# A change to a kernel

A Trainium2 kernel in Tile for eight cores. Each change is traced through the code before it is run; then its result is given, and at the end why.

## The inputs

From the reference program:

~~~python
D_MODEL = 1024
BATCH = 1
SEQ = 256
DEPTH = 1
N_MEM = 256
DA_HEADS = 4
DA_HEAD_DIM = 64
DA_V_DIM = 2 * DA_HEAD_DIM
DA_WIDTH = DA_HEADS * 2 * DA_HEAD_DIM
ROPE_THETA = 10000.0
Q_BLOCK = 128
SSM_WIDTH = 512
SSM_GROUP = 16
SSM_GROUPS = SSM_WIDTH // SSM_GROUP
SSM_STATE = 64
X_HEADS = 4
X_HEAD_DIM = D_MODEL // X_HEADS
N_EXPERTS = 32
TOP_K = 4
D_FF = D_MODEL
SWIGLU_LIMIT = 7.0
SWIGLU_ALPHA = 1.702
MOE_BLOCK = 256
EPS = 1e-6
IN_WIDTH = 3 * DA_WIDTH + SSM_WIDTH + 2 * D_MODEL
IN_SPLITS = (DA_WIDTH, 2 * DA_WIDTH, 3 * DA_WIDTH, 3 * DA_WIDTH + SSM_WIDTH, 3 * DA_WIDTH + SSM_WIDTH + D_MODEL)
kernel_name = 'hybrid_diffattn_s5_moe_encoder_layer'
~~~

The reference program's inputs, by name, type and shape, before any split over the cores:

~~~text
x: bfloat16 [1, 256, 1024]
mem: bfloat16 [1, 256, 1024]
norm_mix_g: bfloat16 [1, 1024]
w_in: bfloat16 [1, 1024, 4096]
lambda_q1: bfloat16 [1, 64]
lambda_k1: bfloat16 [1, 64]
lambda_q2: bfloat16 [1, 64]
lambda_k2: bfloat16 [1, 64]
subln_g: bfloat16 [1, 128]
ssm_a_re: bfloat16 [1, 2, 32, 64]
ssm_a_im: bfloat16 [1, 2, 32, 64]
ssm_log_dt: bfloat16 [1, 2, 32]
ssm_b_re: bfloat16 [1, 2, 32, 64, 16]
ssm_b_im: bfloat16 [1, 2, 32, 64, 16]
ssm_c_re: bfloat16 [1, 2, 32, 16, 64]
ssm_c_im: bfloat16 [1, 2, 32, 16, 64]
ssm_d: bfloat16 [1, 512]
w_glu: bfloat16 [1, 512, 1024]
w_branch_attn: bfloat16 [1, 512, 1024]
w_branch_ssm: bfloat16 [1, 512, 1024]
w_mix_out: bfloat16 [1, 1024, 1024]
norm_cross_g: bfloat16 [1, 1024]
norm_mem_g: bfloat16 [1, 1024]
w_xq: bfloat16 [1, 1024, 1024]
w_xkv: bfloat16 [1, 1024, 2048]
w_xo: bfloat16 [1, 1024, 1024]
norm_ffn_g: bfloat16 [1, 1024]
w_router: bfloat16 [1, 1024, 32]
b_router: bfloat16 [1, 32]
w_e1: bfloat16 [1, 32, 1024, 2048]
b_e1: bfloat16 [1, 32, 2048]
w_e2: bfloat16 [1, 32, 1024, 1024]
b_e2: bfloat16 [1, 32, 1024]
norm_final_g: bfloat16 [1024]
~~~

## The kernel

This version passes the check below. Parts that the changes do not touch are left out, as marked.

~~~python
import math
import numpy as np
from concourse import mybir
import concourse.bass as bass
ACT = mybir.ActivationFunctionType
ALU = mybir.AluOpType
AX = mybir.AxisListType
BF = mybir.dt.bfloat16
F16 = mybir.dt.float16
F32 = mybir.dt.float32
I32 = mybir.dt.int32
ALL8 = ("core_a", "core_b", "hbm")
CAP = 64
RING = 28
OUTSTANDING = 4
NB = ((0, 768), (768, 1024))
def input_shard_spec():
    return {
        "ssm_a_re": (None, None, ALL8, None),
        "ssm_a_im": (None, None, ALL8, None),
        "ssm_log_dt": (None, None, ALL8),
        "ssm_b_re": (None, None, ALL8, None, None),
# ... lines 23 to 39 left out
def kernel(tc, ins, outs):
    nc = tc.nc
    V, S, G, T, D = nc.vector, nc.scalar, nc.gpsimd, nc.tensor, nc.sync
    groups = [list(range(8))]
# ... lines 44 to 49 left out
    with contextlib.ExitStack() as st:
        K = st.enter_context(tc.sbuf_pool(name="K", bufs=1))
# ... lines 52 to 55 left out
        SM = st.enter_context(tc.sbuf_pool(name="SM", bufs=1))
        RG = st.enter_context(tc.sbuf_pool(name="RG", bufs=RING))
        PS = st.enter_context(tc.psum_pool(name="PS", bufs=8))
        def t2(shape, dt, name):
            return P2.tile(shape, dt, name=name, tag="k2")
        def t1(shape, dt, name):
            return P1.tile(shape, dt, name=name, tag="k1")
        def t5(shape, dt, name):
            return P5.tile(shape, dt, name=name, tag="k5")
        def t4(shape, dt, name):
            return P4.tile(shape, dt, name=name, tag="k4")
        def ring(shape, dt, name):
            return RG.tile(shape, dt, name=name, tag="ring")
        def ps(shape, dt, name):
            return PS.tile(shape, dt, name=name, tag="ps")
        def keep(shape, dt, name):
            return K.tile(shape, dt, name=name)
        def small(name, n=4):
            return SM.tile([128, n], F32, name=name)
        ET = mybir.EngineType
# ... lines 76 to 83 left out
        head_s = pid_s // 2
        mhalf = keep([128, 8], F32, "mhalf")
        V.memset(mhalf[:], -0.5)
        vecs = SM.tile([32, 128], BF, name="vecs")
        vecs2 = SM.tile([32, 128], BF, name="vecs2")
        V.memset(vecs[:], 0.0)
        V.memset(vecs2[:], 0.0)
        ones32 = keep([128, 128], F32, "ones32")
        V.memset(ones32[:], 1.0)
        cpi2 = small("cpi2", 1)
        V.memset(cpi2[:], math.pi / 2)
        BX = t2([128, 2, 4, 4, 16], F16, "BX")
        V.memset(BX[:], 0.0)
        CL = t2([128, 3, 4, 4, 16], F16, "CL")
        V.memset(CL[:], 0.0)
        warm = small("warm", 1)
        S.activation(warm[:], mhalf[:, 0:1], ACT.Exp)
        ldt = SM.tile([4, 2], BF, name="ldt")
        id32 = keep([128, 128], F32, "id32")
        G.dma_start(ldt[:], ins["ssm_log_dt"][0].rearrange("d (g s) -> (d g) s", s=2))
        G.dma_start(vecs[4:8, :], ins["ssm_a_re"][0].rearrange("d (g s) p -> (d g) (s p)", s=2))
        G.dma_start(vecs[8:12, :], ins["ssm_a_im"][0].rearrange("d (g s) p -> (d g) (s p)", s=2))
        G.dma_start(vecs[16:24, :], ins["norm_mix_g"][0].rearrange("(k p) -> k p", p=128))
        G.affine_select(id32[:], ones32[:], pattern=[[1, 128]], compare_op=ALU.is_equal, fill=0.0, base=0, channel_multiplier=-1)
        iot = keep([128, 256], F32, "iot")
        G.iota(iot[:], pattern=[[1, 256]], base=0, channel_multiplier=0, allow_small_or_imprecise_dtypes=True)
        G.dma_start(vecs2[3:4, 0:64], ins["ssm_d"][:, :])
        G.dma_start(vecs2[2:3, :], ins["subln_g"][:, :])
# ... lines 112 to 114 left out
        head = pid // 2
        half = pid % 2
        spread = t5([32, 2, 128], F16, "spread")
        quarter = id32[0:32, 0:32].unsqueeze(1)
        V.tensor_copy(spread[:, 0, :].rearrange("p (a r) -> p a r", a=4), quarter.to_broadcast([32, 4, 32]))
        for a_, sign in ((0, -1.0), (1, 1.0)):
            V.tensor_scalar(spread[:, 1, :].rearrange("p (a r) -> p a r", a=4)[:, a_::2, :], quarter.to_broadcast([32, 2, 32]), sign, None, ALU.mult)
        w_in = ins["w_in"]
        def cols(dst, src, c0, n):
            D.dma_start(dst, src[0, :, bass.ds(c0, n)].rearrange("(k p) c -> p k c", p=128))
        wA = ring([128, 2048], BF, "wA")
        wu = wA[:, 0:512].rearrange("p (k c) -> p k c", k=8)
# ... lines 127 to 133 left out
        bre = SM.tile([128, 4, 16], BF, name="bre")
        bim = SM.tile([128, 4, 16], BF, name="bim")
# ... lines 136 to 139 left out
        cre = SM.tile([64, 2, 64], BF, name="cre")
        cim = SM.tile([64, 2, 64], BF, name="cim")
# ... lines 142 to 148 left out
        cols(wgs, w_in, pid_s * 128 + 3072, 128)
        wD = t2([128, 8, 128], BF, "wD")
        wglu, wbs = wD[0:64], wD[64:128]
        for i in range(2):
            D.dma_start(wglu[:, :, 64 * i:64 * i + 64],
                        ins["w_glu"][0, :, bass.ds(pid_s * 64 + 512 * (1 - i), 64)].rearrange("(r p) c -> p r c", p=64))
        wxk = ring([128, 8, 256], BF, "wxk")
        cols(wxk[:], ins["w_xkv"], head_s * 256, 256)
# ... lines 157 to 161 left out
        D.dma_start(wmix[:], ins["w_mix_out"][0].rearrange("(r p i) c -> p r (i c)", p=64, i=2))
        wxo = t2([128, 8, 128], BF, "wxo")[:]
        wxq = ring([128, 8, 256], BF, "wxq")
        D.dma_start(wxq[:], ins["w_xq"][0].rearrange("(k p) c -> p k c", p=128))
        D.dma_start(wxo.rearrange("p (h i) c -> p h (i c)", i=2), ins["w_xo"][0].rearrange("(h p i) c -> p h (i c)", h=4, i=2))
        ech = []
        chunk = {}
        def stream(dst, src):
            d_ = D.dma_start(dst, src)
            ahead = 8 if len(ech) >= 92 else OUTSTANDING
            if len(ech) >= ahead:
                tc.add_manual_dep(d_.ins, ech[-ahead].ins.name,
                                  mybir.DependencyInfo(mybir.DependencyClass.Sync, mybir.DependencyReason.DATA), reason="pace")
            ech.append(d_)
        gown = keep([128, 128], BF, "gown")
        grow = SM.tile([1, 128], BF, name="grow")
        for e in range(4):
            for k in range(8):
                if (e, k) == (1, 0):
                    for (c0, c1), o_ in zip(NB, (0, 768)):
                        w_ = (c1 - c0) // 8
                        D.dma_start(grow[:, c0 // 8:c1 // 8], ins["norm_final_g"][bass.ds(pid_s * w_ + o_, w_)].unsqueeze(0))
                t = ring([128, 2, 1024], BF, "ech")
                for u in range(2):
                    stream(t[:, u, :], ins["w_e1"][0, e, 128 * k:128 * k + 128, 1024 * u:1024 * u + 1024])
                chunk[e, 1, k] = t
        for blk in range(4):
            for pr in range(2):
                pair = (2 * pr, 2 * pr + 1)
                for e in pair:
                    chunk[e, 2, blk] = ring([128, 8, 256], BF, "ech")
                for u in range(2):
                    for e in pair:
                        for f0, f1 in ((4, 6), (6, 8)) if (e, u, blk) == (3, 1, 3) else ((4 * u, 4 * u + 4),):
                            stream(chunk[e, 2, blk][:, f0:f1, :],
                                   ins["w_e2"][0, e, 128 * f0:128 * f1, 256 * blk:256 * blk + 256].rearrange("(f p) d -> p f d", p=128))
        OA = keep([128, 8, 128], F16, "OA")
        YX = keep([128, 8, 256], F16, "YX")
        YG, OS, XO = YX[0:64], YX[64:128], YX
        MH = keep([128, 2064], F32, "MH")
        MG = [MH[0:64, 0:1024].bitcast(F16).rearrange("p (r t) -> p r t", r=8), YX[0:64]]
        HC = MH[:, 1024:1536].bitcast(F16).rearrange("p (r t) -> p r t", r=8)
        HS = MH[:, 2048:2064].rearrange("p (r t) -> p r t", r=8)
        T6f = MH[:, 0:1296].rearrange("p (r t) -> p r t", r=8)
        T6 = T6f.bitcast(F16)
        idb = keep([128, 128], BF, "idb")
        V.tensor_copy(idb[:], id32[:])
        id16 = keep([128, 128], F16, "id16")
        V.tensor_copy(id16[:], id32[:])
        perm = keep([128, 128], F16, "perm")
        V.tensor_copy(perm[:].rearrange("p (c t r) -> p c t r", c=2, t=2),
                      id32[:].rearrange("p (c t r) -> p c t r", c=2, t=2)[:, :, ::-1, :])
        def rms_a(ss, n, width, name):
            a = small(name + "_a", n)
            V.tensor_scalar(a[:], ss, 1.0 / width, 1e-6, ALU.mult, ALU.add)
            r = small(name + "_r", n)
            return a, r
        def rms(ss, n, width, name):
            a, r = rms_a(ss, n, width, name)
            G.tensor_tensor(r[:], a[:], mhalf[:, 0:n], ALU.pow)
            return r
        vp = ps([128, 32], BF, "vp")
        vT = SM.tile([128, 32], F32, name="vT")
        xss = small("xss", 2)
        jk0 = t2([128, 1024], BF, "jk0")
        jk1 = t2([128, 1024], BF, "jk1")
        V.tensor_tensor_reduce(jk1[:], x[:, 0, :], x[:, 0, :], 1.0, 0.0, ALU.mult, ALU.add, xss[:, 0:1])
        V.tensor_copy(vecs[0:4, :].rearrange("r (s p) -> r s p", s=2), ldt[:].unsqueeze(2).to_broadcast([4, 2, 64]))
        T.transpose(vp[:], vecs[:], idb[0:32, 0:32])
        S.activation(jk0[:], x[:, 1, :], ACT.Square, accum_out=xss[:, 1:2])
        V.tensor_copy(vT[:], vp[:])
        dt4 = small("dt4")
        S.activation(dt4[:], vT[:, 0:4], ACT.Exp)
        xr = rms(xss[:], 2, 1024.0, "hn")
        xown = t5([128, 2, 128], BF, "xown")
        G.tensor_copy(xown[:], x[:, :, bass.ds(pid * 128, 128)])
        G.dma_start(vecs2[8:16, :], ins["norm_mem_g"][0].rearrange("(k p) -> k p", p=128))
        G.dma_start(vecs2[0:1, :], ins["norm_cross_g"][:, :])
        G.dma_start(vecs2[1:2, :], ins["norm_ffn_g"][:, :])
        are, aim = vT[:, 4:8], vT[:, 8:12]
# ... lines 242 to 246 left out
        MAGIC = 12582912.0
# ... lines 248 to 251 left out
        cs1 = SM.tile([128, 2, 4], F32, name="cs1")
# ... lines 253 to 255 left out
        rnd = t4([128, 4, 256], F32, "rnd")
        rc = t2([128, 4, 256], F16, "rc")
        rs = t2([128, 4, 256], F16, "rs")
        for j in (2, 3):
            G.tensor_scalar(ph[:, j, :], iot[:], turn[:, j:j + 1], None, ALU.mult)
            G.tensor_scalar(rnd[:, j, :], ph[:, j, :], MAGIC, MAGIC, ALU.add, ALU.subtract)
            G.tensor_tensor(rnd[:, j, :], ph[:, j, :], rnd[:, j, :], ALU.subtract)
        def transposes(src, idn, dt, name):
            pp_ = []
            for q in range(2):
                p = ps([128, 4, 256], dt, name + "_p")
                for kk in range(4):
                    for j in range(2):
                        k = 4 * q + kk
                        T.transpose(p[:, kk, 128 * j:128 * j + 128], src[:, j, 128 * k:128 * k + 128], idn[:])
                pp_.append(p)
            return pp_
        def evac(hT, pp_, gcol, ks, on_dve):
            for k in ks:
                g = gcol[:, k:k + 1]
                p = pp_[k // 4][:, k % 4, :]
                if on_dve:
                    V.tensor_scalar(hT[:, k, :], p, g, None, ALU.mult)
                else:
                    S.activation(hT[:, k, :], p, ACT.Copy, scale=g)
        def warmers(n):
            wp = ps([128, 512], F32, "wp")
            for _ in range(n):
                T.matmul(wp[:], idb[:], iot[:].bitcast(BF), start=True, stop=True)
        def mm8(out, lhs, rhs, n=8):
            for k in range(n):
                T.matmul(out, lhs(k), rhs(k), start=(k == 0), stop=(k == n - 1))
        hnT = t4([128, 8, 256], F16, "hnT")
        xp_ = transposes(x, idb, BF, "x")
        evac(hnT, xp_, vT[:, 16:24], (0, 1, 4), True)
        rdg = t1([128, 2, 128], F32, "rdg")
        for j in range(2):
            V.tensor_scalar(rdg[:, j, :], id32[:], xr[:, j:j + 1], None, ALU.mult)
        evac(hnT, xp_, vT[:, 16:24], (5, 6), True)
        evac(hnT, xp_, vT[:, 16:24], (2, 3, 7), False)
        warmers(4)
        rbp = ps([128, 256], F32, "rbp")
        T.matmul(rbp[:], ones32[:], rdg[:].rearrange("p j t -> p (j t)"), start=True, stop=True)
        RB = SM.tile([128, 256], F32, name="RB")
        S.activation(RB[:], rbp[:], ACT.Copy)
        up = ps([64, 256], F32, "up")
        mm8(up[:], lambda k: wu[:, k, :], lambda k: hnT[:, k, :])
        for j in range(2):
            V.tensor_scalar(ph[:, j, :], iot[:], turn[:, j:j + 1], None, ALU.mult)
# ... lines 305 to 319 left out
        V.tensor_tensor(ci[:], tC[:], den[:], ALU.mult)
        crb = cr[:].unsqueeze(2).to_broadcast([128, 4, 16])
        cib = ci[:].unsqueeze(2).to_broadcast([128, 4, 16])
        u1, u2, u3, u4 = [t5([128, 4, 16], F32, "u%d" % i) for i in range(4)]
        V.tensor_tensor(u1[:], crb, bre[:], ALU.mult)
        V.tensor_tensor(u2[:], cib, bim[:], ALU.mult)
        V.tensor_tensor(u3[:], crb, bim[:], ALU.mult)
        V.tensor_tensor(u4[:], cib, bre[:], ALU.mult)
        for g in range(4):
            gp, g2 = g // 2, g % 2
            sl = slice(64 * g2, 64 * g2 + 64)
            dst = BX[:].rearrange("q c (d a) g h -> q c d a g h", d=2)
            uu = [t[:].rearrange("q (d a) h -> q d a h", d=2) for t in (u1, u2, u3, u4)]
            V.tensor_tensor(dst[sl, 0, :, gp, g, :], uu[0][sl, :, gp, :], uu[1][sl, :, gp, :], ALU.subtract)
            V.tensor_tensor(dst[sl, 1, :, gp, g, :], uu[2][sl, :, gp, :], uu[3][sl, :, gp, :], ALU.add)
        kp = ps([128, 2, 256], F32, "kp")
        mm8(kp[:, 0, :], lambda k: wk[:, k, :], lambda k: hnT[:, k, :])
        bbp = ps([64, 8, 128], F16, "bbp")
        for i in range(8):
            T.transpose(bbp[:, i, :], BX[:, i // 4, i % 4, :, :].rearrange("q g h -> q (g h)"), id16[:])
        BB = t2([64, 8, 128], F16, "BB")
        BBv, bbv = [t[:].rearrange("q (c d a) n -> q d c (a n)", c=2, d=2) for t in (BB, bbp)]
        S.activation(BBv[:, 0], bbv[:, 0], ACT.Copy)
        uT = t5([64, 256], F16, "uT")
        V.tensor_tensor(uT[:], up[:], RB[0:64, :], ALU.mult)
        bu = [t2([128, 4, 256], F16, "bu%d" % c) for c in range(2)]
        bps = {}
        def b_of(d):
            for c in range(2):
                bp = ps([128, 2, 256], F32, "bp")
                for gp in range(2):
                    T.matmul(bp[:, gp, :], BB[:, c * 4 + d * 2 + gp, :], uT[:], start=True, stop=True)
                bps[d, c] = bp
        b_of(0)
# ... lines 354 to 360 left out
        b_of(1)
        mm8(kp[:, 1, :], lambda k: wq[:, k, :], lambda k: hnT[:, k, :])
        vp_ = ps([128, 2, 128], F32, "vp_")
        for j in range(2):
            mm8(vp_[:, j, :], lambda k: hnT[:, k, 128 * j:128 * j + 128], lambda k: wv[:, k, :])
        rtp = ps([128, 2, 256], F32, "rtp")
        for c in range(2):
            T.matmul(rtp[:, c, :], spread[:, c, :], rope32[:, c, :], start=True, stop=True)
        S.activation(ph[:, 2:4, :], rnd[:, 2:4, :], ACT.Abs)
        rope = t2([128, 2, 256], F16, "rope")
        S.activation(rope[:], rtp[:], ACT.Copy)
        S.activation(rs[:, 2:4, :], rnd[:, 2:4, :], ACT.Sin, scale=-tw)
        S.activation(rc[:, 2:4, :], ph[:, 2:4, :], ACT.Sin, bias=cpi2[:], scale=-tw)
        for c in range(2):
            S.activation(bu[c][:, 2:4, :], bps[1, c][:], ACT.Copy)
        ropeR = t2([128, 2, 256], F32, "ropeR")
        for i in range(2):
            G.tensor_tensor(ropeR[:, i, :], rope[:, i, :], RB[:], ALU.mult)
        own_q = bass.ds(half * 128, 128)
        kqa = [t5([128, n], F16, "kqa") for n in (256, 128)]
        kqb = [t5([128, n], F16, "kqb") for n in (256, 128)]
        S.activation(kqa[0][:], kp[:, 0, :], ACT.Copy)
        S.activation(kqa[1][:], kp[:, 1, own_q], ACT.Copy)
# ... lines 384 to 389 left out
        for i, c0 in enumerate((0, 256)):
            n = 256 - 128 * i
            T.matmul(kqp[:, c0:c0 + n], perm[:], kqa[i][:], start=True, stop=True)
            S.activation(kqb[i][:], kqp[:, c0:c0 + n], ACT.Copy)
        def rope_apply(i, sl, n, name):
            a, b = [t1([128, n], F32, name + "_ab") for _ in range(2)]
            o = t5([128, n], F16, name)
            G.tensor_tensor(a[:], kqa[i][:], ropeR[:, 0, sl], ALU.mult)
            G.tensor_tensor(b[:], kqb[i][:], ropeR[:, 1, sl], ALU.mult)
            G.tensor_tensor(o[:], a[:], b[:], ALU.add)
            return o
        for g in range(4):
            gp, g2 = g // 2, g % 2
            sl = slice(64 * g2, 64 * g2 + 64)
            dst = CL[:].rearrange("q v (d a) g h -> q v d a g h", d=2)
            cs_ = cp[:].rearrange("q c (d a h) -> q c d a h", d=2, a=2)
            S.activation(dst[sl, 0, :, gp, g, :], cs_[sl, 0, :, gp, :], ACT.Copy)
            S.activation(dst[sl, 1:3, :, gp, g, :], cs_[sl, :, :, gp, :], ACT.Copy, scale=-1.0)
        S.activation(warm[:], rc[:, 2, 0:1], ACT.Tanh)
        vt = t5([128, 2, 128], F16, "vt")
        for j in range(2):
            S.activation(vt[:, j, :], vp_[:, j, :], ACT.Copy, scale=xr[:, j:j + 1])
        mss = small("mss", 2)
        for j in range(2):
            jk = t2([128, 1024], BF, "jkm")
            S.activation(jk[:], mem[:, j, :], ACT.Square, accum_out=mss[:, j:j + 1])
        zri = t4([128, 2, 4, 256], F16, "zri")
        zr, zi = zri[:, 0], zri[:, 1]
# ... lines 418 to 420 left out
        def ssm_in(d):
            sl = slice(2 * d, 2 * d + 2)
            m1, m2, m3, m4 = ms[d]
            V.tensor_tensor(m1[:], rc[:, sl, :], bu[0][:, sl, :], ALU.mult)
            V.tensor_tensor(m2[:], rs[:, sl, :], bu[1][:, sl, :], ALU.mult)
            V.tensor_tensor(m1[:], m1[:], m2[:], ALU.add)
            E4 = G if d == 1 else V
            E4.tensor_tensor(m4[:], rs[:, sl, :], bu[0][:, sl, :], ALU.mult)
            V.tensor_tensor(m3[:], rc[:, sl, :], bu[1][:, sl, :], ALU.mult)
            V.tensor_tensor(m3[:], m3[:], m4[:], ALU.subtract)
        def ssm_scan(d):
            m1, m2, m3, m4 = ms[d]
            for src, z in ((m1, zr), (m3, zi)):
                for gp in range(2):
                    j = 2 * d + gp
                    i_, o_ = src[:, gp, :], z[:, j, :]
                    if d == 1:
                        i_, o_ = i_[:, ::-1], o_[:, ::-1]
                    V.tensor_tensor_scan(o_, mag[:, j:j + 1].to_broadcast([128, 256]), i_, 0.0, ALU.mult, ALU.add)
        def ssm_out(d):
            nonlocal n_left
            sl = slice(2 * d, 2 * d + 2)
            for i, (a, z, v) in enumerate(((rc, zr, 0), (rs, zi, 1), (rc, zi, 2), (rs, zr, 2))):
                pr = ms[d][i]
                V.tensor_tensor(pr[:], a[:, sl, :], z[:, sl, :], ALU.mult)
                for gp in range(2):
                    n_left -= 1
                    T.matmul(yp[:], CL[:, v, 2 * d + gp, :, :].rearrange("q g h -> q (g h)"), pr[:, gp, :],
                             start=(n_left == 15), stop=(n_left == 0))
        ssm_in(0)
        ssm_scan(0)
        ssm_in(1)
        kT = rope_apply(0, slice(0, 256), 256, "kT")
        qT = rope_apply(1, own_q, 128, "qT")
        vT2 = SM.tile([128, 32], F32, name="vT2")
        V.tensor_copy(vT2[:], vp2[:])
        dg = t5([64, 64], F16, "dg")
        V.tensor_scalar(dg[:], id32[0:64, 0:64], vT2[0:64, 3:4], None, ALU.mult)
        lq = SM.tile([64, 2], F32, name="lq")
        V.tensor_tensor(lq[:], vT2[0:64, 16:18], vT2[0:64, 18:20], ALU.mult)
        ssm_out(0)
        T.matmul(yp[:], dg[:], uT[:], start=False, stop=False)
        lsp = ps([128, 2], F32, "lsp")
        T.matmul(lsp[:], ones32[0:64, :], lq[:], start=True, stop=True)
        sps = []
        for c in range(2):
            sp = ps([128, 256], F32, "sp")
            T.matmul(sp[:], qT[64 * c:64 * c + 64, :], kT[64 * c:64 * c + 64, :], start=True, stop=True)
            sps.append(sp)
        mx = small("mx", 2)
        Z = small("Z", 2)
        Pc = [t5([128, 256], F16, "Pc%d" % c) for c in range(2)]
        ssm_scan(1)
        warmers(3)
        ssm_out(1)
        def paired(out, lhs, rhs, n):
            for k in range(n):
                for i in range(2):
                    T.matmul(out[64 * i:64 * i + 64, :], lhs(k)[:, i::2], rhs(k), start=(k == 0), stop=(k == n - 1))
        def gate_of(w, name):
            p = ps([128, 256], F32, name + "_p")
            paired(p, lambda k: w[:, k, :], lambda k: hnT[:, k, :], 8)
            return p
        gap = gate_of(wga, "ga")
        gsp = gate_of(wgs, "gs")
        warmers(6)
        sg = [t1([128, 256], F32, n) for n in ("tga", "tgs")]
        with tc.collective(replica_groups=groups, shared_outs=[t[:] for t in (OA, YX, MH)], sems=8) as cc:
            sem = list(cc.sems)
            def gather(i, dst, src):
                cc.remote_dma_broadcast_einops(dst, src, remote_sem=sem[i], repeat="R p f -> S p R f")
                cc.wait_inc(sem[i], 16, acquire=[dst])
            for c in range(2):
                V.reduce_max(mx[:, c:c + 1], sps[c][:], AX.X)
            V.tensor_scalar(mx[:], mx[:], -0.125, None, ALU.mult)
            y2 = t1([64, 256], F32, "y2")
            S.activation(y2[:], yp[:], ACT.Square, scale=math.sqrt(0.044715))
            V.scalar_tensor_tensor(y2[:], y2[:], 1.0, yp[:], ALU.add, ALU.mult)
            def exp_of(c):
                S.activation(Pc[c][:], sps[c][:], ACT.Exp, bias=mx[:, c:c + 1], scale=0.125, accum_out=Z[:, c:c + 1])
            exp_of(0)
            S.activation(y2[:], y2[:], ACT.Tanh, scale=math.sqrt(2.0 / math.pi))
            gy = t5([64, 256], F16, "gy")
            V.scalar_tensor_tensor(gy[:], y2[:], 1.0, yp[:], ALU.add, ALU.mult)
            gather(1, YG, gy[:])
            exp_of(1)
            ls = small("ls", 2)
            S.activation(ls[:], lsp[:], ACT.Exp)
            nlam = small("nlam", 1)
            V.tensor_scalar(nlam[:], ls[:, 1:2], ls[:, 0:1], -0.2, ALU.subtract, ALU.add)
            mn = t4([128, 2, 1024], F16, "mn")
            V.reciprocal(Z[:], Z[:])
            V.tensor_tensor(Z[:, 1:2], Z[:, 1:2], nlam[:], ALU.mult)
            w1 = t1([128, 256], F32, "w1")
            V.tensor_scalar(w1[:], Pc[0][:], Z[:, 0:1], None, ALU.mult)
            wa = t5([128, 256], F16, "wa")
            V.scalar_tensor_tensor(wa[:], Pc[1][:], Z[:, 1:2], w1[:], ALU.mult, ALU.add)
            mr = rms(mss[:], 2, 1024.0, "mn")
            S.activation(mn[:, 0, :], mem[:, 0, :], ACT.Copy, scale=mr[:, 0:1])
            wtp = ps([128, 2, 128], F16, "wtp")
            for j in range(2):
                T.transpose(wtp[:, j, :], wa[:, 128 * j:128 * j + 128], id16[:])
            wT = t5([128, 2, 128], F16, "wT")
            V.tensor_copy(wT[:], wtp[:])
            warmers(2)
# ... lines 526 to 528 left out
            for j in range(2):
                T.matmul(op[:], wT[:, j, :], vt[:, j, :], start=(j == 0), stop=(j == 1))
            ojunk = t5([128, 128], F32, "ojunk")
            oss = small("oss", 1)
            S.activation(ojunk[:], op[:], ACT.Square, accum_out=oss[:])
            for th in sg:
                S.activation(th[:], th[:], ACT.Tanh, scale=0.5)
            V.tensor_scalar(mn[:, 1, :], mem[:, 1, :], mr[:, 1:2], None, ALU.mult)
            orr = rms(oss[:], 1, 128.0, "or")
            on = t5([128, 128], F16, "on")
            V.tensor_scalar(on[:], op[:], orr[:, 0:1], 0.4, ALU.mult, ALU.mult)
            glp = ps([128, 256], F32, "glp")
            mm8(glp[:], lambda k: wglu[:, k, :], lambda k: YG[:, k, :])
            gth = t1([128, 256], F32, "gth")
            S.activation(gth[64:128], glp[0:64], ACT.Tanh, scale=0.25)
            osT = t5([128, 256], F16, "osT")
            otp = ps([128, 128], F16, "otp")
            T.transpose(otp[:], on[:], id16[:])
            oT = t5([128, 128], F16, "oT")
            V.scalar_tensor_tensor(osT[64:128], gth[64:128], 1.0, glp[64:128], ALU.add, ALU.mult)
            gather(2, OS, osT[64:128])
            V.tensor_scalar(oT[:], otp[:], vT2[:, 2:3], None, ALU.mult)
            gather(0, OA[:], oT[:])
            mnT = t4([128, 8, 256], F16, "mnT")
            mp_ = transposes(mn, id16, F16, "mn")
            evac(mnT, mp_, vT2[:, 8:16], (0, 2, 4, 6), True)
            evac(mnT, mp_, vT2[:, 8:16], (1, 3, 5, 7), False)
            xkT = SM.tile([128, 2, 256], F16, name="xkT")
            for m in range(2):
                p = ps([128, 256], F32, "xkp")
                mm8(p[:], lambda k: wxk[:, k, 128 * m:128 * m + 128], lambda k: mnT[:, k, :])
                S.activation(xkT[:, m, :], p[:], ACT.Copy)
            bap = ps([128, 256], F32, "bap")
            paired(bap, lambda h: wba[:, h, :], lambda h: OA[:, 2 * h:2 * h + 2, :], 4)
            V.scalar_tensor_tensor(sg[0][:], sg[0][:], 1.0, bap[:], ALU.add, ALU.mult)
            bsp = ps([128, 256], F32, "bsp")
            paired(bsp, lambda k: wbs[:, k, :], lambda k: OS[:, k, :], 8)
            V.scalar_tensor_tensor(sg[1][:], sg[1][:], 1.0, bsp[:], ALU.add, ALU.mult)
            mg_ = t5([128, 256], F16, "mg_")
            V.scalar_tensor_tensor(mg_[:], sg[1][:], 0.125, sg[0][:], ALU.mult, ALU.add)
            for i in range(2):
                cc.remote_dma_broadcast_einops(MG[i], mg_[64 * i:64 * i + 64, :], remote_sem=sem[3], repeat="R p f -> S p R f")
            cc.wait_inc(sem[3], 32, acquire=MG)
            xv = SM.tile([128, 2, 256], F16, name="xv")
            for j in range(2):
                p = ps([128, 256], F32, "xvp")
                mm8(p[:], lambda k: mnT[:, k, 128 * j:128 * j + 128], lambda k: wxv[:, k, :])
                S.activation(xv[:, j, :], p[:], ACT.Copy)
            warmers(5)
            tri = keep([128, 128], F16, "tri")
            G.affine_select(tri[:], ones32[:], pattern=[[1, 128]], compare_op=ALU.is_gt, fill=0.0, base=0, channel_multiplier=-1)
            ones16 = keep([128, 128], F16, "ones16")
            G.memset(ones16[:], 1.0)
            onesb = keep([128, 1], BF, "onesb")
            G.memset(onesb[:], 1.0)
            wr = SM.tile([128, 32], BF, name="wr")
            G.dma_start(wr[:], ins["w_router"][0])
            brt = SM.tile([128, 32], BF, name="brt")
            G.dma_start(brt[:], ins["b_router"][0:1, :].to_broadcast([128, 32]))
            be1 = SM.tile([16, 4, 128], BF, name="be1")
            G.dma_start(be1[:], ins["b_e1"][0].rearrange("e (f p) -> f e p", p=128))
            be2 = keep([4, 1024], BF, "be2")
            G.dma_start(be2[:], ins["b_e2"][0])
            hp = ps([128, 256], F32, "hp")
            for j in range(2):
                T.matmul(hp[:, 128 * j:128 * j + 128], xown[:, j, :], id16[:], start=(j == 0), stop=False)
            for k in range(8):
                for i in range(2):
                    T.matmul(hp[:], wmix[:, k, 128 * i:128 * i + 128], MG[i][:, k, :], start=False, stop=(k == 7 and i == 1))
            warmers(4)
            hm8 = t2([128, 4, 256], F16, "hm8")
            def sumsq_cols(src, dst, name):
                q = t5([128, 256], BF, name + "_sq")
                S.activation(q[:], src, ACT.Square)
                p = ps([128, 2], F32, name + "_sp")
                for j in range(2):
                    T.matmul(p[:, j:j + 1], q[:, 128 * j:128 * j + 128], onesb[:, 0:1], start=True, stop=True)
                V.tensor_copy(dst, p[:])
            V.tensor_scalar(hm8[:, 0, :], hp[:], vT2[:, 0:1], None, ALU.mult)
            V.tensor_copy(hm8[:, 1:4, :], hm8[:, 0:1, :].to_broadcast([128, 3, 256]))
            cc.remote_dma_broadcast_einops(HC, hm8[:].rearrange("p a (b f) -> p (a b) f", b=2), remote_sem=sem[4],
                                           rearrange="R p S f -> S p R f")
            cc.wait_inc(sem[4], 16, acquire=[HC])
            hss = SM.tile([128, 2], F32, name="hss")
            sumsq_cols(hp[:], hss[:], "hs")
            hT = SM.tile([128, 256], F32, name="hT")
            S.activation(hT[:], hp[:], ACT.Copy)
            gather(7, HS, hss[:])
            iot16 = keep([128, CAP], F16, "iot16")
            G.tensor_scalar(iot16[:], iot[:, 0:CAP], 1.0, None, ALU.add)
            epst = small("epst", 1)
            G.memset(epst[:], 1e-6)
            sel16 = keep([16, 2, 8, 64], F16, "sel16")
            G.affine_select(sel16[:].rearrange("p w f s -> p (w f) s"), ones16[0:16, 0:1].unsqueeze(2).to_broadcast([16, 16, 64]),
                            pattern=[[1, 16], [0, 64]], compare_op=ALU.is_equal, fill=0.0, base=0, channel_multiplier=-1)
            css = SM.tile([128, 2], F32, name="css")
            V.tensor_reduce(css[:], HS.rearrange("p r t -> p t r"), AX.X, ALU.add)
            csh = SM.tile([128, 1], F32, name="csh")
            V.tensor_copy(csh[:], css[:, bass.ds(half, 1)])
            crr = rms(csh[:], 1, 1024.0, "cr")
            twos = keep([4, 2, 2, 64], F16, "twos")
            G.memset(twos[:], 2.0)
            sel2 = keep([4, 2, 2, 64], F16, "sel2")
            G.affine_select(sel2[:].rearrange("p a b s -> p (a b) s"), twos[:].rearrange("p a b s -> p (a b) s"),
                            pattern=[[1, 4], [0, 64]], compare_op=ALU.is_equal, fill=0.0, base=0, channel_multiplier=-1)
            H2M = t4([128, 2, 1024], F16, "H2M")
            G.memset(H2M[:], 0.0)
            warmers(8)
            xqp = ps([128, 2, 128], F32, "xqp")
            for m in range(2):
                mm8(xqp[:, m, :], lambda k: wxq[:, k, 128 * m:128 * m + 128], lambda k: HC[:, k, :])
            xqT = t5([128, 2, 128], F16, "xqT")
            V.tensor_copy(xqT[:], xqp[:])
            csc = SM.tile([128, 2], F32, name="csc")
            V.tensor_scalar(csc[:, 0:1], crr[:], 1.0 / 16, None, ALU.mult)
            V.tensor_scalar(csc[:, 1:2], crr[:], -1.0 / 16, None, ALU.mult)
            warmers(2)
            xsp = ps([128, 256], F32, "xsp")
            for m in range(2):
                T.matmul(xsp[:], xqT[:, m, :], xkT[:, m, :], start=(m == 0), stop=(m == 1))
            xm = SM.tile([128, 2], F32, name="xm")
            V.reduce_max(xm[:, 0:1], xsp[:], AX.X)
            V.tensor_tensor(xm[:, 0:1], xm[:, 0:1], csc[:, 1:2], ALU.mult)
            xP = t5([128, 256], F16, "xP")
            S.activation(xP[:], xsp[:], ACT.Exp, bias=xm[:, 0:1], scale=csc[:, 0:1], accum_out=xm[:, 1:2])
            S.activation(warm[:], css[:, 0:1], ACT.Sqrt)
            V.reciprocal(xm[:, 1:2], xm[:, 1:2])
            V.tensor_scalar(xP[:], xP[:], xm[:, 1:2], None, ALU.mult)
            warmers(5)
            xtp = ps([128, 2, 128], F16, "xtp")
            for j in range(2):
                T.transpose(xtp[:, j, :], xP[:, 128 * j:128 * j + 128], id16[:])
            xPT = t5([128, 2, 128], F16, "xPT")
            V.tensor_copy(xPT[:], xtp[:])
            xop = ps([128, 2, 128], F32, "xop")
            for m in range(2):
                for j in range(2):
                    T.matmul(xop[:, m, :], xv[:, j, m::2], xPT[:, j, :], start=(j == 0), stop=(j == 1))
            xoT = t5([128, 256], F16, "xoT")
            V.tensor_copy(xoT[:], xop[:].rearrange("p m q -> p (m q)"))
            gather(5, XO[:], xoT[:])
            warmers(13)
            h2p = ps([128, 256], F32, "h2p")
            for k in range(8):
                h_, m = k // 2, k % 2
                T.matmul(h2p[:], wxo[:, k, :], XO[:, 2 * h_:2 * h_ + 2, 128 * m:128 * m + 128], start=(k == 0), stop=(k == 7))
            h2 = SM.tile([128, 256], F32, name="h2")
            V.tensor_tensor(h2[:], h2p[:], hT[:], ALU.add)
            hf = t5([128, 256], F16, "hf")
            V.tensor_scalar(hf[:], h2[:], vT2[:, 1:2], None, ALU.mult)
            msgf = SM.tile([128, 162], F32, name="msg")
            msg = msgf[:].bitcast(F16)
            warmers(3)
            tp6 = ps([128, 2, 128], F16, "tp6")
            lp6 = ps([128, 2, 32], F32, "lp6")
            hq = t5([128, 256], BF, "hq")
            S.activation(hq[:], h2[:], ACT.Square)
            for j in range(2):
                T.transpose(tp6[:, j, :], hf[:, 128 * j:128 * j + 128], id16[:])
                T.matmul(lp6[:, j, :], hf[:, 128 * j:128 * j + 128], wr[:], start=True, stop=True)
            S.activation(msg[:, 0:256], tp6[:].rearrange("p j d -> p (j d)"), ACT.Copy)
            hsp = ps([128, 2], F32, "hsp")
            for j in range(2):
                T.matmul(hsp[:, j:j + 1], hq[:, 128 * j:128 * j + 128], onesb[:, 0:1], start=True, stop=True)
            V.tensor_copy(msg[:, 256:320], lp6[:].rearrange("p j e -> p (j e)"))
            V.tensor_copy(msgf[:, 160:162], hsp[:])
            gather(6, T6f, msgf[:])
            h2tp = ps([128, 2, 128], F32, "h2tp")
            for j in range(2):
                T.transpose(h2tp[:, j, :], h2[:, 128 * j:128 * j + 128], id32[:])
            V.tensor_copy(H2M[:, :, bass.ds(pid * 128, 128)], h2tp[:])
            gnp = ps([128, 128], F32, "gnp")
            T.matmul(gnp[:], ones16[0:1, :], grow[:], start=True, stop=True)
            S.activation(gown[:], gnp[:], ACT.Copy)
            btp = ps([128, 4, 16], F32, "btp")
            for e in range(4):
                T.matmul(btp[:, e, :], be1[:, e, :], idb[0:16, 0:16], start=True, stop=True)
            be1T = SM.tile([128, 4, 16], F32, name="be1T")
            S.activation(be1T[:], btp[:], ACT.Copy)
            warmers(11)
        fss = SM.tile([128, 2], F32, name="fss")
        V.tensor_reduce(fss[:], T6f[:, :, 160:162].rearrange("p r t -> p t r"), AX.X, ALU.add)
        frr = SM.tile([128, 2], F32, name="frr")
        S.activation(frr[:], fss[:], ACT.Sqrt, bias=epst[:], scale=1.0 / 1024.0)
        lgp = ps([128, 2, 32], F32, "lgp")
        for rr in range(8):
            T.matmul(lgp[:].rearrange("p j e -> p (j e)"), id16[:], T6[:, rr, 256:320], start=(rr == 0), stop=(rr == 7))
        V.reciprocal(frr[:], frr[:])
        lg = SM.tile([128, 2, 32], F32, name="lg")
        top = SM.tile([128, 2, 8], F32, name="top")
        nmax = SM.tile([128, 2], F32, name="nmax")
        mask = SM.tile([128, 2, 4], F16, name="mask")
        gate = SM.tile([128, 2, 4], F32, name="gate")
        gz = SM.tile([128, 2], F32, name="gz")
        g4 = SM.tile([128, 2, 4], F32, name="g4")
        own_e = bass.ds(pid * 4, 4)
        for j in range(2):
            V.scalar_tensor_tensor(lg[:, j, :], lgp[:, j, :], frr[:, j:j + 1], brt[:], ALU.mult, ALU.add)
# ... lines 727 to 731 left out
        pp = ps([128, 2, 4], F32, "pp")
        T.matmul(pp[:, 0, :], tri[:], mask[:, 0, :], start=True, stop=True)
        T.matmul(pp[:, 1, :], tri[:], mask[:, 1, :], start=True, stop=False)
        T.matmul(pp[:, 1, :], ones16[:], mask[:, 0, :], start=False, stop=True)
        cntp = ps([128, 4], F32, "cntp")
        for j in range(2):
            T.matmul(cntp[:], ones16[:], mask[:, j, :], start=(j == 0), stop=(j == 1))
        posm = SM.tile([128, 2, 4], F32, name="posm")
        V.scalar_tensor_tensor(posm[:], pp[:], 1.0, mask[:], ALU.add, ALU.mult)
        SG = t1([128, 2, 4, CAP], F16, "SG")
        SW = t1([128, 2, 4, CAP], F16, "SW")
        xs = t4([128, 8, 4 * CAP], F16, "xs")
        def select(pr):
            for e in (2 * pr, 2 * pr + 1):
                for j in range(2):
                    V.tensor_scalar(SG[:, j, e, :], iot16[:], posm[:, j, e:e + 1], frr[:, j:j + 1], ALU.is_equal, ALU.mult)
        def gather_x(pr):
            for q in range(4):
                p = ps([128, 2, 2 * CAP], F32, "xsg")
                for kk in range(2):
                    for j in range(2):
                        T.matmul(p[:, kk, :], T6[:, 2 * q + kk, 128 * j:128 * j + 128],
                                 SG[:, j, 2 * pr:2 * pr + 2, :].rearrange("p e s -> p (e s)"), start=(j == 0), stop=(j == 1))
                (V.tensor_copy if q % 2 else S.copy)(xs[:, 2 * q:2 * q + 2, 2 * CAP * pr:2 * CAP * pr + 2 * CAP], p[:])
# ... lines 756 to 760 left out
        cnt = SM.tile([1, 8], I32, name="cnt")
        V.tensor_copy(cnt[:, 0:4], cntp[0:1, :])
        V.reduce_max(cnt[:, 4:5], cntp[0:1, :], AX.X)
        V.tensor_scalar(nmax[:], top[:, :, 0], -1.0, None, ALU.mult)
        for j in range(2):
# ... lines 766 to 773 left out
        CW = SM.tile([128, 2, 256], F16, name="CW")
        def combine_weights():
            wtg = ps([128, 2, 256], F16, "wtg")
            for pr in range(2):
                for j in range(2):
                    T.transpose(wtg[:, pr, 128 * j:128 * j + 128], SW[:, j, 2 * pr:2 * pr + 2, :].rearrange("p e s -> p (e s)"), id16[:])
            S.activation(CW[:], wtg[:], ACT.Copy)
        OVER_ENGINES = (ET.PE, ET.Activation, ET.DVE, ET.Pool, ET.SP)
        def overflow_pass(e, it, bf, basef):
            iob, oh, sw, cw, xo, act, gt, th, l1, yo, wts, hb, wk_, zero = bf
            one = bass.ds(e, 1)
            yq = [h[0:64].rearrange("p f s -> p (f s)") for h in hb]
            V.tensor_scalar(iob[:], iot16[:], basef[:, bass.ds(it, 1)], None, ALU.add)
            for j in range(2):
                V.tensor_scalar(oh[:, j, :], iob[:], posm[:, j, one], None, ALU.is_equal)
# ... lines 789 to 794 left out
            for w in range(2):
                T.matmul(hb[w][:], be1[:, one, :].rearrange("p a q -> p (a q)"), sel16[:, w, :, :], start=True, stop=False)
            wt = wts[0]
            with tc.For_i(0, 8, 1) as k:
                G.dma_start(wt[:], ins["w_e1"][0, one, bass.ds(k * 128, 128), :].rearrange("a p c -> (a p) c"))
                for j in range(2):
# ... lines 801 to 831 left out
        def overflow():
            with tc.If(worst > CAP):
# ... lines 834 to 839 left out
                basef = SM.tile([128, 4], F32, name="basef")
# ... lines 841 to 884 left out
        def token_first():
            sp = ps([128, 2, 128], F32, "sp")
            for i in range(2):
                T.matmul(sp[64:128, i, :], acts[3][:, 6 + i, :], id16[:], start=True, stop=True)
            S.activation(aS[64:128], sp[64:128], ACT.Copy, scale=0.5)
        def token_second():
            tp = ps([128, 2, 256], F32, "tpt")
            for i in range(2):
                T.matmul(tp[:, i, :], aS[64:128, i, :], CW[64:128, 1, :], start=True, stop=True)
            V.tensor_copy(aT[:], tp[:])
        def second(blk, pr, middle=None, at=4):
            cs = slice(256 * blk, 256 * blk + 256)
            yp2 = ps([128, 256], F32, "yp2")
            T.matmul(yp2[:], sel2[:, pr, :, :].rearrange("p b s -> p (b s)"), be2[:, cs], start=True, stop=False)
            for f in range(8):
                if f == at and middle:
                    middle()
                for i, e in enumerate((2 * pr, 2 * pr + 1)):
                    if (e, blk) != (3, 3) or f < 6:
                        T.matmul(yp2[64 * i:64 * i + 64, :], acts[e][:, f, :], chunk[e, 2, blk][:, f, :], start=False,
                                 stop=(f == (5 if (e, blk) == (3, 3) else 7)))
            S.activation(ys[pr][:, cs], yp2[:], ACT.Copy, scale=0.5)
        def total(blk):
            cs = slice(256 * blk, 256 * blk + 256)
            cp = [ps([128, 256], F32, "cmb") for _ in range(2)]
            for j in range(2):
                for pr in range(2):
                    T.matmul(cp[j][:], CW[:, pr, 128 * j:128 * j + 128], ys[pr][:, cs], start=(pr == 0), stop=(pr == 1))
                V.tensor_tensor(part[0][:, j, cs], cp[j][:], H2M[:, j, cs], ALU.add)
        last = []
        def last_first():
            last.extend(ps([128, 256], F32, "cmb") for _ in range(2))
            for j in range(2):
                T.matmul(last[j][:], id16[:], H2M[:, j, 768:1024], start=True, stop=False)
        def last_pair(pr):
            for j in range(2):
                T.matmul(last[j][:], CW[:, pr, 128 * j:128 * j + 128], ys[pr][:, 768:1024], start=False, stop=(pr == 1))
        def last_total():
            for f in range(2):
                for j in range(2):
                    T.matmul(last[j][:], aT[:, f, 128 * j:128 * j + 128], chunk[3, 2, 3][:, 6 + f, :], start=False, stop=False)
            for j in (1, 0):
                T.matmul(last[j][:], CW[:, 1, 128 * j:128 * j + 128], ys[1][:, 768:1024], start=False, stop=True)
                (V.tensor_copy if j else S.copy)(part[1][:, j, :], last[j][:])
# ... lines 929 to 943 left out
        fbf = SM.tile([128, 36], F32, name="fb")
        fb = fbf[:, 0:32].bitcast(F16).rearrange("p (j f) -> p j f", j=2)
        with tc.collective(replica_groups=groups, shared_outs=[R7[0][:], R7[1][:], F8a[:], F8bf[:]], sems=4) as cc:
            sems = list(cc.sems)
            def send(n):
                cc.remote_dma_broadcast_einops(R7[n][:], part[n][:], remote_sem=sems[n], rearrange="R p j (S f) -> S p R j f")
                cc.wait_inc(sems[n], 16, acquire=[R7[n][:]])
            def sum_of(n):
                w_ = 32 if n else 96
                rp = ps([128, 2, w_], F32, "rp")
                for r in range(8):
                    T.matmul(rp[:], id16[:], R7[n][:, r, :, :], start=(r == 0), stop=(r == 7))
                return rp
# ... lines 957 to 973 left out
            def middle():
                last_first()
                total(2)
# ... lines 977 to 984 left out
            cc.remote_dma_broadcast_einops(F8a[:], fa[:].rearrange("p j f -> p (j f)"), remote_sem=sems[2], repeat="R p f -> S p R f")
            cc.wait_inc(sems[2], 16, acquire=[F8a[:]])
            next(n0)
            rp1 = sum_of(1)
            next(norm_of(1, rp1))
            cc.remote_dma_broadcast_einops(F8bf[:], fbf[:], remote_sem=sems[3], repeat="R p f -> S p R f")
            cc.wait_inc(sems[3], 16, acquire=[F8bf[:]])
        ess = SM.tile([128, 2], F32, name="ess")
        V.tensor_reduce(ess[:], F8bf[:, :, 32:36].rearrange("p r (t k) -> p t r k", t=2), AX.XY, ALU.add)
# ... lines 994 to 998 left out
        def scale_out(eng, j, n, r0, r1):
            w_ = 32 if n else 96
            src = (F8b if n else F8a)[:, r0:r1, w_ * j:w_ * j + w_]
            o = ot[:, j, 768 * n + w_ * r0:768 * n + w_ * r1].rearrange("p (r f) -> p r f", f=w_)
            if eng is S:
                S.activation(o, src, ACT.Copy, scale=err[:, j:j + 1])
            else:
                V.tensor_scalar(o, src, err[:, j:j + 1], None, ALU.mult)
# ... lines 1007 to 1017 left out
~~~

## The check

Each version is built for the chip and then run in the instruction-level simulator with its race detector on. The run must end, and the outputs must be finite and agree with the reference within bounds. A version can fail by a data race, a semaphore race, a deadlock, NaN or inf, wrong values, a read of memory that it has not written, or a refusal by the build. The simulator fills memory that was never written with NaN and refuses most reads of bytes that still belong to an earlier tile. Tile gives a tile its slot at its first write; tiles of one tag take their slots in the order in which the code first writes them, while other ready work may be reordered; a deadlock over slots is found when the kernel is built.

## Change 1, to the kernel above

~~~diff
--- before.py
+++ after.py
@@ -198,10 +198,10 @@
         OA = keep([128, 8, 128], F16, "OA")
         YX = keep([128, 8, 256], F16, "YX")
         YG, OS, XO = YX[0:64], YX[64:128], YX
-        MH = keep([128, 2064], F32, "MH")
+        MH = keep([128, 1544], F32, "MH")
         MG = [MH[0:64, 0:1024].bitcast(F16).rearrange("p (r t) -> p r t", r=8), YX[0:64]]
-        HC = MH[:, 1024:1536].bitcast(F16).rearrange("p (r t) -> p r t", r=8)
-        HS = MH[:, 2048:2064].rearrange("p (r t) -> p r t", r=8)
+        HCf = MH[:, 1024:1544].rearrange("p (r t) -> p r t", r=8)
+        HC = HCf.bitcast(F16)
         T6f = MH[:, 0:1296].rearrange("p (r t) -> p r t", r=8)
         T6 = T6f.bitcast(F16)
         idb = keep([128, 128], BF, "idb")
@@ -485,7 +485,7 @@
         gsp = gate_of(wgs, "gs")
         warmers(6)
         sg = [t1([128, 256], F32, n) for n in ("tga", "tgs")]
-        with tc.collective(replica_groups=groups, shared_outs=[t[:] for t in (OA, YX, MH)], sems=8) as cc:
+        with tc.collective(replica_groups=groups, shared_outs=[t[:] for t in (OA, YX, MH)], sems=7) as cc:
             sem = list(cc.sems)
             def gather(i, dst, src):
                 cc.remote_dma_broadcast_einops(dst, src, remote_sem=sem[i], repeat="R p f -> S p R f")
@@ -596,24 +596,20 @@
                 for i in range(2):
                     T.matmul(hp[:], wmix[:, k, 128 * i:128 * i + 128], MG[i][:, k, :], start=False, stop=(k == 7 and i == 1))
             warmers(4)
-            hm8 = t2([128, 4, 256], F16, "hm8")
-            def sumsq_cols(src, dst, name):
-                q = t5([128, 256], BF, name + "_sq")
-                S.activation(q[:], src, ACT.Square)
-                p = ps([128, 2], F32, name + "_sp")
-                for j in range(2):
-                    T.matmul(p[:, j:j + 1], q[:, 128 * j:128 * j + 128], onesb[:, 0:1], start=True, stop=True)
-                V.tensor_copy(dst, p[:])
-            V.tensor_scalar(hm8[:, 0, :], hp[:], vT2[:, 0:1], None, ALU.mult)
-            V.tensor_copy(hm8[:, 1:4, :], hm8[:, 0:1, :].to_broadcast([128, 3, 256]))
-            cc.remote_dma_broadcast_einops(HC, hm8[:].rearrange("p a (b f) -> p (a b) f", b=2), remote_sem=sem[4],
-                                           rearrange="R p S f -> S p R f")
-            cc.wait_inc(sem[4], 16, acquire=[HC])
-            hss = SM.tile([128, 2], F32, name="hss")
-            sumsq_cols(hp[:], hss[:], "hs")
+            hm8f = keep([128, 8, 65], F32, "hm8")
+            hm8 = hm8f[:].bitcast(F16)
+            hsq = t5([128, 256], BF, "hsq")
+            S.activation(hsq[:], hp[:], ACT.Square)
+            hsp1 = ps([128, 2], F32, "hsp1")
+            for j in range(2):
+                T.matmul(hsp1[:, j:j + 1], hsq[:, 128 * j:128 * j + 128], onesb[:, 0:1], start=True, stop=True)
+            V.tensor_scalar(hm8[:, 0:2, 0:128], hp[:].rearrange("p (b f) -> p b f", b=2), vT2[:, 0:1], None, ALU.mult)
+            V.tensor_copy(hm8[:, 2:8, 0:128].rearrange("p (a b) f -> p a b f", b=2), hm8[:, 0:2, 0:128].unsqueeze(1).to_broadcast([128, 3, 2, 128]))
+            V.tensor_copy(hm8f[:, :, 64].rearrange("p (a b) -> p a b", b=2), hsp1[:].unsqueeze(1).to_broadcast([128, 4, 2]))
+            cc.remote_dma_broadcast_einops(HCf, hm8f[:], remote_sem=sem[4], rearrange="R p S f -> S p R f")
+            cc.wait_inc(sem[4], 16, acquire=[HCf])
             hT = SM.tile([128, 256], F32, name="hT")
             S.activation(hT[:], hp[:], ACT.Copy)
-            gather(7, HS, hss[:])
             iot16 = keep([128, CAP], F16, "iot16")
             G.tensor_scalar(iot16[:], iot[:, 0:CAP], 1.0, None, ALU.add)
             epst = small("epst", 1)
@@ -621,10 +617,8 @@
             sel16 = keep([16, 2, 8, 64], F16, "sel16")
             G.affine_select(sel16[:].rearrange("p w f s -> p (w f) s"), ones16[0:16, 0:1].unsqueeze(2).to_broadcast([16, 16, 64]),
                             pattern=[[1, 16], [0, 64]], compare_op=ALU.is_equal, fill=0.0, base=0, channel_multiplier=-1)
-            css = SM.tile([128, 2], F32, name="css")
-            V.tensor_reduce(css[:], HS.rearrange("p r t -> p t r"), AX.X, ALU.add)
             csh = SM.tile([128, 1], F32, name="csh")
-            V.tensor_copy(csh[:], css[:, bass.ds(half, 1)])
+            V.tensor_reduce(csh[:], HCf[:, :, 64], AX.X, ALU.add)
             crr = rms(csh[:], 1, 1024.0, "cr")
             twos = keep([4, 2, 2, 64], F16, "twos")
             G.memset(twos[:], 2.0)
@@ -636,7 +630,7 @@
             warmers(8)
             xqp = ps([128, 2, 128], F32, "xqp")
             for m in range(2):
-                mm8(xqp[:, m, :], lambda k: wxq[:, k, 128 * m:128 * m + 128], lambda k: HC[:, k, :])
+                mm8(xqp[:, m, :], lambda k: wxq[:, k, 128 * m:128 * m + 128], lambda k: HC[:, k, 0:128])
             xqT = t5([128, 2, 128], F16, "xqT")
             V.tensor_copy(xqT[:], xqp[:])
             csc = SM.tile([128, 2], F32, name="csc")
@@ -651,7 +645,7 @@
             V.tensor_tensor(xm[:, 0:1], xm[:, 0:1], csc[:, 1:2], ALU.mult)
             xP = t5([128, 256], F16, "xP")
             S.activation(xP[:], xsp[:], ACT.Exp, bias=xm[:, 0:1], scale=csc[:, 0:1], accum_out=xm[:, 1:2])
-            S.activation(warm[:], css[:, 0:1], ACT.Sqrt)
+            S.activation(warm[:], csh[:], ACT.Sqrt)
             V.reciprocal(xm[:, 1:2], xm[:, 1:2])
             V.tensor_scalar(xP[:], xP[:], xm[:, 1:2], None, ALU.mult)
             warmers(5)
~~~

### Trace

1. The hunks, in order.
 - MH shrinks from `[128, 2064]` to `[128, 1544]`. `HS` goes, and `HCf = MH[:, 1024:1544]` is viewed as 8 rows of 65 fp32, with `HC` its fp16 bitcast (rows of 130).
 - The collective takes `sems=7` instead of 8.
 - `hm8` moves from tag k2 to a K tile `hm8f [128, 8, 65]` F32. `hsq` (k5) and `hsp1` (tag ps) replace the tiles of `sumsq_cols`, the broadcast copies are reshaped, one send on `sem[4]` carries everything, and `gather(7, HS, …)` goes.
 - `css` goes, and `csh` is reduced straight from `HCf[:, :, 64]`.
 - The xq matmuls read `HC[:, k, 0:128]`.
 - The `warm` Sqrt reads `csh`.

2. Geometry. 1544 − 1024 = 520 = 8·65, so the rearrange with r=8 fits. Row r starts at fp32 column 1024 + 65r. Its fp16 elements 0..127 are fp32 columns 0..63, and fp32 column 64 is fp16 elements 128 and 129. For r=7 the last column is 1024 + 455 + 64 = 1543, the end of the tile. `T6f = MH[:, 0:1296]` and MG's 0:1024 still fit, and no printed line names a column past 1543. The row pitch is 260 bytes, a multiple of 4, so both views meet the element-alignment rule.

3. Is every byte of `hm8f` written before the send? `hm8[:, 0:2, 0:128]` fills fp32 columns 0..63 of rows 0 and 1. `hm8[:, 2:8, 0:128]` split as (3, 2, 128) takes `hm8[:, 0:2, 0:128].unsqueeze(1).to_broadcast([128, 3, 2, 128])`, which covers rows 2..7. `hm8f[:, :, 64]` takes `hsp1` broadcast to (4, 2), which is column 64 of all eight rows. 64 + 1 = 65 columns in 8 rows leaves no byte unwritten. The copy's source rows 0–1 and destination rows 2–7 are disjoint, so a two-port mode splitting the halves cannot read overwritten data.

4. Are these operands legal? All three writes are VectorE into SBUF. The inputs `hp` and `hsp1` are PSUM, one tensor each, beside the SBUF per-partition scalar `vT2[:, 0:1]`. The (3, 2, 128) copy has three free dims, as has the `perm` copy `p c t r`. `csh` is a [128, 1] fp32 sum of [128, 8] fp32, so nothing accumulates in low precision.

5. Does each core get the right half and the right sum? The send is `R p S f -> S p R f`, so row S of the sender goes to core S, into row R of its `HCf`.
 - Row S = 2a + b holds tokens 128b..128b+127, and b = S % 2 is `half` on core S. Row 0 has b=0, row 3 has b=1, row 7 has b=1.
 - The sum: `T.matmul(hsp1[:, j:j + 1], hsq[:, 128 * j:128 * j + 128], onesb[:, 0:1], …)` puts on partition p the sum over the 128 local features of token 128j + p. Row S carries `hsp1[:, S % 2]`.
 - `csh[p]` then sums the 8 senders for token 128·half + p. The old `css[:, bass.ds(half, 1)]` was the same number, so `crr` keeps its value.

6. `hsp1` has two `start=True` matmuls in one bank. The second clears the has-written bits of the bank but not its data, as the Trainium skill's PSUM page states. Column 0 takes no further accumulation, so both columns survive. `onesb` is set by `G.memset(onesb[:], 1.0)` earlier in the block.

7. `hp` is read by ScalarE (`hsq`, later `hT`) and VectorE (`hm8`) in one bank. That skill page makes simultaneous access an error, but the Tile framework orders same-bank accesses of two engines within a tensor. The `hp` accumulation ends at k=7, i=1, before both by data dependence. `hsp1` is its own ps tile, so TensorE writes another bank.

8. Semaphores. Indices printed in this collective: `gather` uses 1, 2, 0, 5 and 6, MG uses 3, and HCf uses 4. The highest is 6, so 7 suffice. Each index has one wait: 16 everywhere, 32 on `sem[3]` for its two sends. Removing the gather on 7 removes its increments and its wait together, so no orphan stays. Lines 526 to 528 are left out. `sem[4]` still has one broadcast and one wait of 16, now with `acquire=[HCf]`, which covers column 64 as well as the fp16 data. The reduction and the matmuls therefore both follow the arrival.

9. Does the sum now sit where a later message lands? `HS` at 2048 was clear of `T6f`. Column 64 of row r is at 1088, 1153, 1218, 1283, 1348, …, so rows 0..3 lie below 1296 and are overwritten by `gather(6, T6f, msgf[:])`. Can a fast core's message arrive before a slow core has reduced `csh`?
 - On the slow core: `csh` → `crr` → `csc` → Exp with `scale=csc[:, 0:1]` → `xP` → `xtp` → `xPT` → `xop` → `xoT` → `gather(5, XO[:], xoT[:])`. The reduction is a data ancestor of its XO send.
 - On the fast core: `msgf` derives from `h2`, from `h2p`, whose matmuls read `XO` after the `sem[5]` wait for all 16 increments, the slow core's included.
 - So each T6 write follows every core's read of column 64. The matmul reads of `HC` are ancestors of the same `xoT` through `xqT`. The overlap closes.

10. Does anything occupy MH 1024..1543 before HCf arrives? MG ends at column 1024, on partitions 0..63. The region is otherwise untouched until T6. A fast core's HCf send may land early, on bytes with no reader.

11. Can the sender's `hm8f` be overwritten in flight? It is a `keep` tile of unique name, written once. The Sqrt on `csh[:]` reads an SM tile of its own, [128, 1] into `warm` [128, 1], with a positive sum. `csh` is not rewritten.

12. Space. `hm8f` adds 8·65·4 = 2080 bytes to K, and MH loses 520·4 = 2080. The net is zero, and `hss` and `css` leave SM. k2 loses one tile of 2048 bytes, and others of that size remain (`wD`, `ropeR`), so the slot size holds.

13. Slots. Taking `hm8` out of k2 removes a wait for an older slot and adds none. k5 keeps one bf16 square tile at this place, and ps keeps one small tile while `hp` is held. ScalarE makes `hsq` from `hp`, TensorE makes `hsp1`, then VectorE copies, a chain with no back edge. A cycle over slots has no edge to start from.

14. Stale names. `HS`, `hss`, `css` and `sumsq_cols` have no remaining printed use, and the later square sum is written inline with `hq` and `hsp`.

15. Weighing. No fault followed from any hunk. The riskiest new access is the reduction of `HCf[:, :, 64]` in bytes that T6 reuses, closed by the chain through `gather(5, XO[:], xoT[:])`. What remains uncertain is the left-out lines and the builder's handling of the 65-wide fp32 rows. The forecast is that the version passes.

Verdict before the run: it passes the check (chance of passing: 91 in 100).

### Result

The version passed the check.

## Why change 1 passed

A near version produced NaN or inf:

~~~text
concourse.bass_interp.WorkerFailure: Worker process crashed during simulation: 1 (exit code 1), 2 (exit code 1), 4 (exit code 1), 5 (exit code 1), 6 (exit code 1), 7 (exit code 1), 8 (exit code 1)
Worker 1 raised bass_rust.NonfiniteError: hm8_968 has 3 nan elements, 0.018028846153846156%
(The other workers' errors are in this exception's `raised`, and on stderr.)
~~~

From that version to this one:

~~~diff
--- before.py
+++ after.py
@@ -607,6 +607,6 @@
             V.tensor_copy(hm8[:, 2:8, 0:128].rearrange("p (a b) f -> p a b f", b=2), hm8[:, 0:2, 0:128].unsqueeze(1).to_broadcast([128, 3, 2, 128]))
             V.tensor_copy(hm8f[:, :, 64].rearrange("p (a b) -> p a b", b=2), hsp1[:].unsqueeze(1).to_broadcast([128, 4, 2]))
-            cc.remote_dma_broadcast_einops(HC, hm8, remote_sem=sem[4], rearrange="R p S f -> S p R f")
-            cc.wait_inc(sem[4], 16, acquire=[HC])
+            cc.remote_dma_broadcast_einops(HCf, hm8f[:], remote_sem=sem[4], rearrange="R p S f -> S p R f")
+            cc.wait_inc(sem[4], 16, acquire=[HCf])
             hT = SM.tile([128, 256], F32, name="hT")
             S.activation(hT[:], hp[:], ACT.Copy)
~~~

The easiest place to break was the send. `hm8f` holds two kinds of data: columns 0..63 are pairs of fp16 values, and column 64 is an fp32 sum from `hsp1`. The kept line sends `HCf, hm8f[:]`, so the sum travels as one finite fp32 value. The fp16 pairs are safe in that view too: an fp32 inf or NaN needs an upper half whose fp16 exponent bits are all ones, which no finite fp16 value has.

The near version sent the fp16 view `hm8` to `HC`. In that view column 64 is elements 128 and 129, and the half-words of an fp32 number can spell an fp16 NaN. The message fits: 3 nan elements at 0.018028846% means 3 of 16640, which is 128 × 130, one destination's row of the fp16 view. Unwritten bytes are unlikely, since the two versions share the three lines that fill all 65 columns.

`HC` and `HCf` cover the same bytes, so the order of accesses is unchanged; only the element type differs. The rule, inferred from the message's count and the two sends, is that values are tested for finiteness in the dtype of the access. The later fp16 reads stop at `HC[:, k, 0:128]`, so they never take the sum's halves. The DMA page calls the default operation a memcpy, so the same NaN patterns would probably be harmless on a chip; not run.

The reuse of these bytes by `T6f` is ordered through `gather(5, XO[:], xoT[:])`: a peer's `msgf` needs every core's `xoT`, which needs that core's `csh`.

The trace in hindsight. Step 9 closed the largest ordering risk, and step 3 showed that every byte is written. The trace never asked in which dtype the mixed buffer is sent, which is where the near version broke; step 2 came closest with "fp32 column 64 is fp16 elements 128 and 129" but tested only fit and alignment. The result settles the doubt of step 15 about the 65-wide fp32 rows and, for these runs, the left-out lines. Step 8 rested partly on lines 526 to 528, left out.

To carry over. When two dtypes are packed into one message, check that the view used for the send, and for each read, gives finite values for every element it covers, since the simulator judges the bits in that view's dtype.
